# A change to a kernel

A Trainium2 kernel in raw Bass. Each change is traced through the code before it is run; then its result is given, and at the end why.

## The inputs

From the reference program:

~~~python
D_MODEL = 1024
BATCH = 1
SEQ = 256
DEPTH = 2
CONV_DIM = 512
CONV_WIDTH = 31
SB_HEADS = 8
SB_HEAD_DIM = 64
SB_DIM = SB_HEADS * SB_HEAD_DIM
SB_BLOCK = 128
GLA_HEADS = 4
GLA_DK = 128
GLA_DV = 128
GLA_KDIM = GLA_HEADS * GLA_DK
GLA_VDIM = GLA_HEADS * GLA_DV
GLA_GATE_RANK = 16
GLA_GATE_TAU = 16.0
GLA_CHUNK = 64
N_BRANCH = 3
IN_SIZES = (2 * CONV_DIM, 3 * SB_DIM, GLA_KDIM, GLA_KDIM, GLA_VDIM, GLA_VDIM, GLA_GATE_RANK, N_BRANCH * D_MODEL)
IN_COLS = 2 * CONV_DIM + 3 * SB_DIM + 2 * GLA_KDIM + 2 * GLA_VDIM + GLA_GATE_RANK + N_BRANCH * D_MODEL
D_FF = 2816
N_EXPERTS = 8
TOP_K = 2
D_FF_EXPERT = 3584
N_ADA = 6
EPS = 1e-6
kernel_name = 'hybrid_gated_conv_stickbreak_gla_moe'
_drawn_inputs = setup_inputs
def setup_inputs(seed: int = 0) -> dict:
    key = jax.random.key(seed)
    ks = iter(jax.random.split(key, 40))
    def nrm(shape, scale):
        return jax.random.normal(next(ks), shape, jnp.float32) * scale
    def gain(shape):
        return 1.0 + nrm(shape, 0.02)
    L = DEPTH
    ND = (DEPTH + 1) // 2
    NM = DEPTH // 2
    return {
        'x': nrm((BATCH, SEQ, D_MODEL), 1.0),
        'c': nrm((BATCH, D_MODEL), 1.0),
        'ada_w': nrm((L, D_MODEL, N_ADA * D_MODEL), 0.5 * D_MODEL ** -0.5),
        'ada_b': nrm((L, N_ADA * D_MODEL), 0.02),
        'mix_pre_g': gain((L, D_MODEL)),
        'mix_post_g': gain((L, D_MODEL)),
        'ffn_pre_g': gain((L, D_MODEL)),
        'ffn_post_g': gain((L, D_MODEL)),
        'w_in': nrm((L, D_MODEL, IN_COLS), D_MODEL ** -0.5),
        'gla_a2': nrm((L, GLA_GATE_RANK, GLA_KDIM), GLA_GATE_RANK ** -0.5),
        'gla_a_b': nrm((L, GLA_KDIM), 0.02),
        'conv_dw': nrm((L, CONV_WIDTH, CONV_DIM), CONV_WIDTH ** -0.5),
        'conv_dw_b': nrm((L, CONV_DIM), 0.02),
        'conv_ln_g': gain((L, CONV_DIM)),
        'conv_ln_b': nrm((L, CONV_DIM), 0.02),
        'gla_norm_g': gain((L, GLA_VDIM)),
        'w_conv_out': nrm((L, CONV_DIM, D_MODEL), CONV_DIM ** -0.5),
        'w_sb_out': nrm((L, SB_DIM, D_MODEL), SB_DIM ** -0.5),
        'w_gla_out': nrm((L, GLA_VDIM, D_MODEL), GLA_VDIM ** -0.5),
        'w_o': nrm((L, D_MODEL, D_MODEL), D_MODEL ** -0.5),
        'ffn_w_gate': nrm((ND, D_MODEL, D_FF), D_MODEL ** -0.5),
        'ffn_w_up': nrm((ND, D_MODEL, D_FF), D_MODEL ** -0.5),
        'ffn_w_down': nrm((ND, D_FF, D_MODEL), D_FF ** -0.5),
        'router_w': nrm((NM, D_MODEL, N_EXPERTS), D_MODEL ** -0.5),
        'moe_w_gate': nrm((NM, N_EXPERTS, D_MODEL, D_FF_EXPERT), D_MODEL ** -0.5),
        'moe_w_up': nrm((NM, N_EXPERTS, D_MODEL, D_FF_EXPERT), D_MODEL ** -0.5),
        'moe_w_down': nrm((NM, N_EXPERTS, D_FF_EXPERT, D_MODEL), D_FF_EXPERT ** -0.5),
    }
def setup_inputs(seed=0):
    import zlib
    import numpy as np
    out = dict(_drawn_inputs(seed))
    spreads = {}
    factors = {'mix_post_g': 2.83,
     'ffn_post_g': 4.062,
     'gla_a_b': 8.0,
     'conv_dw_b': 4.358,
     'conv_ln_g': 3.386,
     'gla_norm_g': 8.0}
    for name, (base, spread) in spreads.items():
        noise = np.random.default_rng([zlib.crc32(name.encode()), seed]).standard_normal(out[name].shape)
        drawn = base * np.exp(spread * noise) if base else spread * noise
        out[name] = __import__('jax').numpy.asarray(drawn.astype(out[name].dtype))
    for name, factor in factors.items():
        out[name] = (out[name] * factor).astype(out[name].dtype)
    return out
~~~

## The kernel

This version passes the check below. Parts that the changes do not touch are left out, as marked.

~~~python
from contextlib import ExitStack
import concourse.bass as bass
import numpy as np
from concourse import mybir
F32 = mybir.dt.float32
F32R = mybir.dt.float32r
I32 = mybir.dt.int32
U32 = mybir.dt.uint32
ALU = mybir.AluOpType
ACT = mybir.ActivationFunctionType
P = 128
D = 1024
T = 256
DEPTH = 2
KC = D // P
CONV = 512
TAPS = 31
SB_HEADS, SB_DH = 8, 64
GLA_HEADS, GLA_D = 4, 128
CH = 64
# ... lines 21 to 28 left out
LAG = 2
WBANKS = 3
# ... lines 31 to 34 left out
PAIRS = D_FF // 256
# ... lines 36 to 49 left out
    for layer in range(DEPTH):
# ... lines 51 to 67 left out
PLAN = plan()
N_UNITS = len(PLAN)
W_UNITS = [u for u in PLAN if u[0] != "ada"]
N_W = len(W_UNITS)
POS = {u: n for n, u in enumerate(PLAN)}
WPOS = {u: n for n, u in enumerate(W_UNITS)}
# ... lines 74 to 80 left out
VECS = {}
# ... lines 82 to 90 left out
A_H = A_X + 2048
A_GATES = A_H + 2048
A_Y = A_GATES + 6144
YW = TAPS - 1 + T
A_SQ = A_Y + 4 * YW
A_SK = A_SQ + 1024
A_SV = A_SK + 1024
A_GQ = A_SV + 1024
A_GK = A_GQ + 1024
A_GV = A_GK + 1024
A_GG = A_GV + 1024
A_ST = A_GG + 1024
A_CONST = A_ST + 2048
C_ID, C_ONES, C_LNEG, C_NEG = (A_CONST + P * i for i in range(4))
C_RS = A_CONST + 4 * P
C_RT = C_RS + T
C_MOD = C_RT + T
# ... lines 108 to 110 left out
C_EPS = C_DEC + 16
A_END = C_EPS + 8
def program(nc, x_t, vecs, glr_w, a2, router, stream, experts, out_t):
    with ExitStack() as ctx:
        def sb(name, shape, dt=F32):
            return ctx.enter_context(nc.sbuf_tensor(name, shape, dt))
        def sem(name):
            return ctx.enter_context(nc.semaphore(name))
# ... lines 119 to 126 left out
        bank = [ctx.enter_context(nc.psum_tensor(f"bank{i}", [P, 512], F32)) for i in range(8)]
        WB = bank[0:3]
        Z = bank[3:5]
        O = bank[5:7]
        M = bank[7]
        def area(at, *dims):
            n = int(np.prod(dims))
            v = ar[:, at:at + n]
            if len(dims) == 2:
                return v.rearrange("p (a b) -> p a b", a=dims[0])
            if len(dims) == 3:
                return v.rearrange("p (a b c) -> p a b c", a=dims[0], b=dims[1])
            return v
# ... lines 140 to 144 left out
        def f32(ap):
            return ap.bitcast(F32)
        x = area(A_X, KC, T)
        hf = area(A_H, KC, T)
        gates = area(A_GATES, 24, T)
# ... lines 150 to 153 left out
        squares = area(A_GATES + 2048, KC, T)
# ... lines 155 to 159 left out
        gq, gk, gv, gg = area(A_GQ, 4, T), area(A_GK, 4, T), area(A_GV, 2, 512), area(A_GG, 4, T)
# ... lines 161 to 167 left out
        gla_o, gla_sq, gla_rs = area(A_SK, 4, T), area(A_ST, 4, T), area(A_SQ, 4, T)
        ident, ones = area(C_ID, P), area(C_ONES, P)
        l_neg, neg = area(C_LNEG, P), area(C_NEG, P)
        rs, rt = area(C_RS, T), area(C_RT, T)
        cond = area(C_COND, KC)
        decay = area(C_DEC, 4, 4)
        eps = area(C_EPS, 8)[:, 0:1]
        def mod(layer, i):
            at = C_MOD + 80 * layer + 8 * i
            return ar[:, at:at + 8]
        SH_M, SC_M, G_M, SH_F, SC_F, G_F, A_M, P_M, A_F, P_F = range(10)
# ... lines 179 to 182 left out
        h_hi, h_lo = split_area(0, KC, T), split_area(2048, KC, T)
# ... lines 184 to 189 left out
        def bcast(row, n):
            return row.unsqueeze(1).to_broadcast([P, n, T])
        h_tok = area(A_GATES, 2 * D)
        moe_y = area(A_GATES + 2048, KC * T)
# ... lines 194 to 209 left out
        index = sb("index", [P, 2, 8], U32)
# ... lines 211 to 213 left out
        merged = area(A_H, KC, T)
        def flat(buffer):
            return buffer.rearrange("p a b -> p (a b)")[:, 0:384]
        SCATTER = (bank[2], bank[3], bank[7], bank[4])
        FB = Z + O
        ADA_TURN = (3, 6, 9)
        loaded = [sem(f"unit_loaded_{i}") for i in range(RAW)]
        hi_written = sem("hi_written")
# ... lines 222 to 236 stand in the diff
        arg_ready, att_ready, att_masked, o_ready = (sem("stick_arg_ready"), sem("stick_att_ready"),
                                                     sem("stick_att_masked"), sem("stick_o_ready"))
        o_split = sem("stick_o_split")
        la_ready, la_read, soft_ready = sem("log_a_ready"), sem("log_a_read"), sem("softplus_ready")
        cum_ready, exp_ready, dec_ready = sem("cumulated"), sem("exponentials_ready"), sem("decayed_ready")
        ke_ready, sc_ready, ke_copied, sc_copied = (sem("k_end_turned"), sem("gla_scores_ready"),
# ... lines 243 to 255 stand in the diff
        conv_taps, scans = sem("conv_taps"), sem("scans")
        htok_turned, htok_copied = sem("h_turned"), sem("h_tok_copied")
# ... lines 258 to 262 left out
        silu_done, act_done, turned = sem("silu_done"), sem("act_done"), sem("act_turned")
        ae_hi_done, ae_split = sem("act_high"), sem("act_split")
# ... lines 265 to 279 stand in the diff
        def wait_read(eng, u):
            for b, before in BANKS[u]:
                eng.wait_ge(bank_read[b], before + 1)
# ... lines 283 to 296 left out
        def _(sp):
            def load(n, value, src):
                sp.wait_ge(released, value)
                sp.dma_start(raw[:, n % RAW, :], src).then_inc(loaded[n % RAW], 16)
            for n in range(RAW):
                sp.dma_start(raw[:, n, :], stream[n]).then_inc(loaded[n], 16)
# ... lines 303 to 309 left out
            def expert_step(step, expert):
                with sp.Fori(0, EU // RAW) as q:
                    for s in range(RAW):
                        load(N_UNITS + s, step * EU + q * RAW + (N_UNITS + s - RAW + 1),
                             experts[bass.ds(expert * EU + q * RAW + s, 1), :, :].rearrange(
                                 "a p n -> p (a n)"))
# ... lines 316 to 322 stand in the diff
        def _(pool):
            pool.dma_start(ar[:, C_VEC:C_VEC + N_VEC], vecs).then_inc(vec_loaded, 16)
            pool.dma_start(x, x_t).then_inc(x_loaded, 16)
            pool.memset(neg, -1.0).then_inc(consts, 1)
            pool.memset(ones, 1.0).then_inc(consts, 1)
# ... lines 328 to 330 left out
            pool.affine_select(ident, ones, [[-1, P]], ALU.is_equal, 0.0, 0, 1).then_inc(consts, 1)
# ... lines 332 to 352 left out
            pool.wait_ge(c_split, DEPTH)
# ... lines 354 to 356 left out
            pool.affine_select(tril, ones, [[1, P]], ALU.is_gt, 0.0, 0, -1).then_inc(moe_consts, 1)
        @block.scalar
        def _(act):
            steps, norms = [0], [0]
            def link(ins):
                steps[0] += 1
                ins.then_inc(act_step, 1)
                act.wait_ge(act_step, steps[0])
            def write_hi(u):
                slot = POS[u] % RAW
                act.wait_ge(loaded[slot], 16 * (POS[u] // RAW + 1))
# ... lines 368 to 381 stand in the diff
                act.activation(to, two(bank[b]), func, scale=scale).then_inc(bank_read[b], 1)
            neg_b = area(C_DEC, 16)[:, 0:4]
            def evacuate(layer, i, u):
                if u[0] == "z" and i in (0, 2):
                    if i == 2:
                        wait_read(act, ("z", layer, 1, 0))
                    copy_unit(u, sig, ACT.Sigmoid)
                elif u[0] == "z" and 4 <= i < 10:
                    part, h = divmod(i - 4, 2)
                    to = sv[:, :, 256 * h:256 * h + 256] if part == 2 else (sq, sk)[part][:, 2 * h:2 * h + 2, :]
                    copy_unit(u, to, scale=SB_DH ** -0.5 if part == 0 else 1.0)
                elif u[0] == "z" and 10 <= i < Z_UNITS:
                    part, h = divmod(i - 10, 2)
                    to = gv[:, :, 256 * h:256 * h + 256] if part == 2 else \
                        (gq, gk, None, gg)[part][:, 2 * h:2 * h + 2, :]
                    copy_unit(u, to, scale=GLA_D ** -0.5 if part == 0 else 1.0)
                elif u[0] == "z" and i >= Z_UNITS:
# ... lines 399 to 402 left out
                        act.wait_ge(la_ready, 2 * layer + 2)
# ... lines 404 to 411 stand in the diff
                act.wait_ge(z_ready, n + 1)
# ... lines 413 to 416 left out
                link(act.activation(e, Z[hh % 2][:, 0:384], ACT.Abs))
                link(act.activation(e, e, ACT.Exp, scale=-1.0))
                act.activation(e, e, ACT.Ln, bias=1.0).then_inc(ln_ready, 1)
            def stick_att(layer, hh):
                act.wait_ge(arg_ready, layer * SB_HEADS + hh + 1)
                act.activation(flat(stick_e[hh % 2]), Z[hh % 2][:, 0:384], ACT.Exp).then_inc(att_ready, 1)
            def log_a(layer, half):
                act.wait_ge(la_ready, 2 * layer + half + 1)
                if half == 0:
                    act.wait_ge(z_ready, SB_HEADS * (layer + 1))
                for k in range(2):
                    h = 2 * half + k
                    act.activation(cum[:, h, :], M[:, T * k:T * k + T], ACT.Abs,
                                   bias=vec(layer, "gla_a_b")[:, h:h + 1]).then_inc(la_read, 1)
                    act.activation(gap[:, h, :], M[:, T * k:T * k + T], ACT.Relu,
                                   bias=neg_b[:, h:h + 1], scale=-1.0).then_inc(la_read, 1)
            def hook(layer, i):
                if i == 1:
# ... lines 435 to 447 stand in the diff
                    act.activation(glr[0:RANK, :], M[0:RANK, 0:T], ACT.Copy).then_inc(lr_copied, 1)
# ... lines 449 to 454 left out
                if i == 21:
# ... lines 456 to 458 left out
                    act.activation(cum, cum, ACT.Ln, bias=1.0).then_inc(soft_ready, 1)
                if i == 22:
                    act.wait_ge(cum_ready, layer + 1)
                    act.wait_ge(o_ready, SB_HEADS * (layer + 1))
                    act.activation(e_in, cum, ACT.Exp, scale=-1.0 / 16).then_inc(exp_ready, 1)
                    act.activation(e_out, cum, ACT.Exp, scale=1.0 / 16).then_inc(exp_ready, 1)
                    act.activation(gap, gap, ACT.Exp, scale=-1.0 / 16).then_inc(exp_ready, 1)
                if i == 24:
                    act.wait_ge(dec_ready, layer + 1)
                    for t in range(2):
                        act.wait_ge(ke_ready, 2 * layer + t + 1)
                        act.activation(ket[:, 512 * t:512 * t + 512], Z[t][:, :], ACT.Copy).then_inc(ke_copied, 1)
                    for t in range(2):
                        act.wait_ge(sc_ready, 2 * layer + t + 1)
                        act.activation(s_t[:, 512 * t:512 * t + 512], O[t][:, :], ACT.Copy).then_inc(sc_copied, 1)
                if i == 26:
                    for t in range(2):
                        act.wait_ge(go_ready, 2 * layer + t + 1)
                        act.activation(gla_o[:, 2 * t:2 * t + 2, :], two(O[t]), ACT.Copy).then_inc(go_copied, 1)
# ... lines 478 to 486 stand in the diff
                    act.wait_ge(centred, layer + 1)
# ... lines 488 to 513 stand in the diff
            for layer in range(DEPTH):
                units = mixer_units(layer)
                for i, u in enumerate(units):
                    write_hi(u)
                    if i >= LAG:
                        evacuate(layer, i - LAG, units[i - LAG])
# ... lines 520 to 529 stand in the diff
                                    act.wait_ge(ff_split, b[2] - 1)
                                copy_unit(b, silu_g[b[2] % 2], ACT.Silu)
# ... lines 532 to 538 left out
            act.activation(prob[:, :, 1], prob[:, :, 0], ACT.Exp).then_inc(exp_done, 1)
            for q in range(4):
                act.wait_ge(htok_turned, q + 1)
                act.activation(h_tok[:, 512 * q:512 * q + 512], (O[0], O[1], M, Z[1])[q][:, :],
                               ACT.Copy).then_inc(htok_copied, 1)
            def moe_hi(step, k, rounds=0):
                slot, landed, s, w = moe_unit(step, k, rounds)
                act.wait_ge(loaded[slot], landed)
                act.wait_ge(consumed, w - SPLIT)
# ... lines 548 to 567 left out
            def expert_result(step):
                act.wait_ge(sel_turned, step + 1)
                act.activation(sel_t, bank[7][:, 0:T], ACT.Copy).then_inc(ye_copied, 1)
                for half in range(2):
                    act.activation(y_e[:, 512 * half:512 * half + 512], bank[5 + half][:, :],
                                   ACT.Copy).then_inc(ye_copied, 1)
            with act.Fori(0, N_EXP) as g:
# ... lines 575 to 585 stand in the diff
            def link(ins):
                steps[0] += 1
                ins.then_inc(dve_step, 1)
                dve.wait_ge(dve_step, steps[0])
            def write_lo(u):
                w = WPOS[u]
                dve.wait_ge(hi_written, w + 1)
                dve.tensor_tensor(w_lo[SLOT[u]], raw[:, POS[u] % RAW, :], f32(w_hi[SLOT[u]]),
                                  ALU.subtract).then_inc(lo_written, 1)
                dve.wait_ge(lo_written, w + 1)
                dve.sem_inc(released, 1)
            def add_ada(u):
                _, layer, g, k = u
# ... lines 599 to 602 left out
                if k == 0:
                    if (layer, g) == (0, 1):
                        dve.wait_ge(ada_reduced, 1)
                    ins = dve.tensor_scalar(acc, w, cond[:, 0:1], None, ALU.mult)
                else:
                    ins = dve.scalar_tensor_tensor(acc, w, cond[:, k:k + 1], acc, ALU.mult, ALU.add)
# ... lines 609 to 612 left out
            def finish_mods(layer, g):
                dve.wait_ge(ada_reduced, 3 * layer + g + 1)
                at = C_MOD + 80 * layer + 16 * g
                link(dve.tensor_tensor(ar[:, at:at + 16], M[:, 16 * g:16 * g + 16],
                                       vec(layer, "ada_b")[:, 16 * g:16 * g + 16], ALU.add))
                if g == 0:
                    ins = dve.scalar_tensor_tensor(mod(layer, A_M), mod(layer, SC_M), 1.0,
                                                   vec(layer, "mix_pre_g"), ALU.add, ALU.mult)
                elif g == 1:
                    ins = dve.tensor_tensor(mod(layer, P_M), mod(layer, G_M), vec(layer, "mix_post_g"), ALU.mult)
                else:
                    link(dve.tensor_tensor(mod(layer, P_F), mod(layer, G_F), vec(layer, "ffn_post_g"), ALU.mult))
                    ins = dve.scalar_tensor_tensor(mod(layer, A_F), mod(layer, SC_F), 1.0,
                                                   vec(layer, "ffn_pre_g"), ALU.add, ALU.mult)
                ins.then_inc(mods_ready, 1)
                dve.wait_ge(mods_ready, 3 * layer + g + 1)
            def split(hi, lo, src, done, value):
# ... lines 630 to 658 stand in the diff
                dve.wait_ge(consumed, WPOS[u] + 1)
                dve.wait_ge(pad_zeroed, layer + 1)
                b, before = BANKS[u][0]
                dve.tensor_tensor(ypad[:, 2 * h:2 * h + 2, TAPS - 1:YW], two(bank[b]), sig,
                                  ALU.mult).then_inc(bank_read[b], 1)
                dve.wait_ge(bank_read[b], before + 1)
            taps_done = {}
            def taps(layer, pair, k0, k1):
                for k in range(k0, min(k1, TAPS)):
                    for c in (2 * pair, 2 * pair + 1):
                        w = vec(layer, "conv_dw")[:, TAPS * c + k:TAPS * c + k + 1]
                        src, acc = ypad[:, c, k:k + T], conv_acc[:, c, :]
                        if k == 0:
                            ins = dve.tensor_scalar(acc, src, w, vec(layer, "conv_dw_b")[:, c:c + 1],
                                                    ALU.mult, ALU.add)
                        else:
                            dve.wait_ge(conv_taps, taps_done[c])
                            ins = dve.scalar_tensor_tensor(acc, src, w, acc, ALU.mult, ALU.add)
# ... lines 677 to 704 left out
            def gla_decay(layer):
# ... lines 706 to 709 left out
                dve.tensor_tensor(e_out, gk, e_out, ALU.mult).then_inc(dec_ready, 1)
            def gla_states(layer):
                for j in range(3):
                    src = (M, Z[0], Z[1])[j]
                    dve.wait_ge(ds_ready, 3 * layer + j + 1)
                    if j == 0:
                        ins = dve.tensor_copy(states[0], src[:, :])
                        link(ins)
                    else:
                        for h in range(GLA_HEADS):
                            c = P * h
                            ins = dve.scalar_tensor_tensor(states[j][:, c:c + P], states[j - 1][:, c:c + P],
                                                           decay[:, h, j:j + 1], src[:, c:c + P],
                                                           ALU.mult, ALU.add)
# ... lines 724 to 730 stand in the diff
                                                  ALU.mult, ALU.mult))
            def merge(layer, i, u):
                _, _, b, half = u
                dve.wait_ge(consumed, WPOS[u] + 1)
                if half == 0:
                    dve.wait_ge(gates_ready, 3 * layer + 1 + (1, 0, 2).index(b))
                if i == 30:
                    dve.wait_ge(cv_silu, 4 * (layer + 1))
                for j in range(2):
                    q = 2 * half + j
                    bk, before = BANKS[u][j]
# ... lines 742 to 758 stand in the diff
                    finish_mods(0, 2)
# ... lines 760 to 780 left out
                if i == 27:
                    gla_scale(layer)
                    dve.wait_ge(mean_copied, layer + 1)
# ... lines 784 to 803 stand in the diff
                for v in order:
# ... lines 805 to 808 left out
            for layer in range(DEPTH):
                units = mixer_units(layer)
# ... lines 811 to 815 left out
                if layer == 0:
                    for i, u in enumerate(FFN_UNITS):
# ... lines 818 to 820 left out
                        if i >= LAG and FFN_UNITS[i - LAG][0] == "up":
# ... lines 822 to 825 left out
                            bk, before = BANKS[b][0]
# ... lines 827 to 944 left out
        def _(pe):
            norms = [0]
# ... lines 947 to 949 left out
            def reduce_mods(layer, g):
                pe.wait_ge(ada_summed, 3 * layer + g + 1)
                acc = ada_acc[layer, g]
                for c in range(16):
# ... lines 954 to 980 stand in the diff
                out = two(bank[BANKS[u][0][0]])
                for t in range(2):
                    for k in range(KC):
                        for n, (w, high) in enumerate(parts(u, s)):
                            mm = pe.matmul(out[:, t, :], (hi if high else lo)[:, k, P * t:P * t + P],
                                           w[:, 256 * k:256 * k + 256],
                                           start=(k == 0 and n == 0), stop=(k == KC - 1 and n == 2))
                mm.then_inc(consumed, 1)
# ... lines 989 to 1012 left out
            def stick_z(layer, hh):
# ... lines 1014 to 1018 left out
                pe.matmul(Z[hh % 2][:, T:T + P], k[:, P:T], q[:, P:T], start=False, stop=False,
                          skip_group_check=True).then_inc(z_ready, 1)
            def stick_sum(layer, hh):
# ... lines 1022 to 1025 left out
                pe.matmul(z[:, T:T + P], l_neg, s[:, T:T + P], start=False, stop=True,
                          skip_group_check=True).then_inc(arg_ready, 1)
            def stick_o(layer, hh):
# ... lines 1029 to 1033 left out
                out = O[c % 2][p:p + 64, :]
                pe.matmul(out[:, 0:T], sv[:, 0, 64 * hh:64 * hh + 64], e[:, 0:T], start=True, stop=False,
                          skip_group_check=True)
                pe.matmul(out[:, P:T], sv[:, 1, 64 * hh:64 * hh + 64], e[:, T:T + P], start=False, stop=True,
# ... lines 1038 to 1044 stand in the diff
                mm.then_inc(lr_ready, 1)
            def log_a(layer, half):
                if half:
# ... lines 1048 to 1138 left out
            for layer in range(DEPTH):
                if layer == 0:
                    pe.wait_ge(mods_ready, 1)
                else:
                    pe.wait_ge(mods_ready, 6)
                    norm_sums()
# ... lines 1145 to 1152 stand in the diff
                        if b == 0:
# ... lines 1154 to 1172 stand in the diff
                            if u == ("gate", 0, t, 0):
                                if g:
# ... lines 1175 to 1177 left out
            pe.wait_ge(h_ready, 4 * KC)
# ... lines 1179 to 1183 left out
            for q in range(4):
                t, half = divmod(q, 2)
# ... lines 1186 to 1275 left out
            def tile(step, r, rounds, t, first):
# ... lines 1277 to 1281 left out
                down(step, k + 4, 1 - odd, 0, t - 1, first=first, rounds=rounds)
                turn(step, odd, t)
                down(step, k + 5, 1 - odd, 1, t - 1, rounds=rounds)
# ... lines 1285 to 1287 left out
            turn_selection()
# ... lines 1289 to 1299 stand in the diff
        return v.reshape(-1, P).T
    vecs = []
    for layer in range(DEPTH):
        for name in VECS:
            if name == "conv_dw":
                w = f[name][layer].reshape(TAPS, 4, P)
                vecs.append(w.transpose(2, 1, 0).reshape(P, 4 * TAPS))
# ... lines 1307 to 1314 left out
    for n, (kind, layer, a, b) in enumerate(PLAN):
# ... lines 1316 to 1369 left out
~~~

## The check

Each version is built for the chip and then run in the instruction-level simulator with its race detector on. The run must end, and the outputs must be finite and agree with the reference within bounds. A version can fail by a data race, a semaphore race, a deadlock, NaN or inf, wrong values, a read of memory that it has not written, or a refusal by the build. The simulator fills memory that was never written with NaN and refuses most reads of bytes that still belong to an earlier tile.

## Change 1, to the kernel above

~~~diff
--- before.py
+++ after.py
@@ -222,15 +222,15 @@
         lo_written = sem("lo_written")
         released = sem("raw_slot_released")
         consumed = sem("unit_consumed")
-        bank_read = [sem(f"bank_read_{i}") for i in range(WBANKS)]
+        bank_read = [sem(f"bank_read_{i}") for i in range(7)]
         x_loaded, vec_loaded, lr_loaded = sem("x_loaded"), sem("vectors_loaded"), sem("low_rank_loaded")
         router_loaded = sem("router_loaded")
         consts, pad_zeroed = sem("constants_written"), sem("pad_zeroed")
         cond_ready = sem("cond_ready")
         ada_summed, ada_reduced, mods_ready = sem("ada_summed"), sem("ada_reduced"), sem("mods_ready")
         dve_step, act_step, pool_step = sem("dve_step"), sem("act_step"), sem("pool_step")
-        norm_squares, norm_sum, norm_rs = sem("norm_squares"), sem("norm_sum"), sem("norm_rs")
-        h_ready, h_split = sem("h_ready"), sem("h_split")
+        norm_squares, norm_sum, norm_root = sem("norm_squares"), sem("norm_sum"), sem("norm_root")
+        h_scaled, h_ready, h_split = sem("h_scaled"), sem("h_ready"), sem("h_split")
         lr_ready, lr_copied = sem("low_rank_ready"), sem("low_rank_copied")
         z_ready, ln_ready, sp_ready, sp_masked = (sem("stick_z_ready"), sem("stick_ln_ready"),
                                                   sem("stick_sp_ready"), sem("stick_sp_masked"))
@@ -243,13 +243,14 @@
                                                     sem("k_end_copied"), sem("gla_scores_copied"))
         sc_masked, ds_ready, st_ready = sem("gla_scores_masked"), sem("d_state_ready"), sem("states_ready")
         go_ready, go_copied, gs_ready = sem("gla_o_ready"), sem("gla_o_copied"), sem("gla_sums_ready")
-        gr_ready = sem("gla_rs_ready")
+        gr_ready = sem("gla_roots_ready")
         conv_done, mean_ready, mean_copied, centred = (sem("conv_done"), sem("conv_mean_ready"),
                                                        sem("conv_mean_copied"), sem("conv_centred"))
-        cv_squared, var_ready, cv_rs, cv_scaled = (sem("conv_squared"), sem("conv_var_ready"),
-                                                   sem("conv_rs_ready"), sem("conv_scaled"))
+        cv_squared, var_ready, cv_root, cv_scaled = (sem("conv_squared"), sem("conv_var_ready"),
+                                                   sem("conv_root_ready"), sem("conv_scaled"))
         cv_silu, gg_silu, gates_ready = sem("conv_silu_ready"), sem("gg_silu_ready"), sem("gates_ready")
         a_split, c_split, s_split = sem("conv_split"), sem("gla_split"), sem("merged_split")
+        merged_pair, merged_hi = sem("merged_pair"), sem("merged_high")
         y_copied, x_updated = sem("y_copied"), sem("x_updated")
         ff_split, down_copied = sem("ffn_split"), sem("ffn_down_copied")
         stored = sem("output_stored")
@@ -265,15 +266,23 @@
         ye_copied, scattered, moe_added = sem("expert_y_copied"), sem("scattered"), sem("moe_added")
         sel_zeroed, sel_w_ready = sem("selection_zeroed"), sem("weighted_selection_ready")
         block = ctx.enter_context(nc.Block())
-        BANKS = {}
-        uses = 0
-        for u in W_UNITS:
-            BANKS[u] = []
-            for _ in range({"out": 2, "down": 0}.get(u[0], 1)):
-                BANKS[u].append((uses % WBANKS, uses // WBANKS))
-                uses += 1
         def mixer_units(layer):
             return [u for u in W_UNITS if u[1] == layer and u[0] in ("z", "out", "wo")]
+        def mixer_place(u):
+            return mixer_units(u[1]).index(u)
+        BANKS = {}
+        used = [0] * 7
+        turn_of = 0
+        for u in W_UNITS:
+            if u[0] == "out" and mixer_place(u) % 3 != 1:
+                at = (5, 6) if mixer_place(u) % 3 == 0 else (3, 4)
+            else:
+                n = {"out": 2, "down": 0}.get(u[0], 1)
+                at = [(turn_of + j) % WBANKS for j in range(n)]
+                turn_of += n
+            BANKS[u] = [(b, used[b]) for b in at]
+            for b in at:
+                used[b] += 1
         FFN_UNITS = [u for u in W_UNITS if u[0] in ("gate", "up", "down")]
         def two(ap):
             return ap.rearrange("p (a b) -> p a b", a=2)
@@ -316,7 +325,7 @@
             with sp.Fori(0, N_EXP) as g:
                 expert_step(g, g)
             over_steps(sp, expert_step)
-            sp.wait_ge(x_updated, 2 * DEPTH)
+            sp.wait_ge(x_updated, 2 * DEPTH * KC)
             sp.dma_start(out_t, x).then_inc(stored, 16)
             sp.wait_ge(stored, 16)
         @block.gpsimd
@@ -368,14 +377,31 @@
                 if FREED[u]:
                     act.wait_ge(consumed, FREED[u])
                 act.activation(w_hi[SLOT[u]], raw[:, slot, :], ACT.Copy).then_inc(hi_written, 1)
-            def rsqrt(to, tmp, sums, n, done):
-                link(act.activation(tmp, sums, ACT.Ln, bias=eps, scale=1.0 / n))
-                act.activation(to, tmp, ACT.Exp, scale=-0.5).then_inc(done, 1)
-            def norm(src):
+            def root(to, sums, n, done):
+                act.activation(to, sums, ACT.Sqrt, bias=eps, scale=1.0 / n).then_inc(done, 1)
+            def norm():
                 norms[0] += 1
-                act.activation(squares, src, ACT.Square).then_inc(norm_squares, 1)
                 act.wait_ge(norm_sum, norms[0])
-                rsqrt(rs, rt, M[:, 0:T], D, norm_rs)
+                root(rt, M[:, 0:T], D, norm_root)
+            def norm_x(updates):
+                for q in range(4):
+                    if updates:
+                        act.wait_ge(x_updated, KC * (updates - 1) + 2 * q + 2)
+                    act.activation(squares[:, 2 * q:2 * q + 2, :], x[:, 2 * q:2 * q + 2, :],
+                                   ACT.Square).then_inc(norm_squares, 1)
+                norm()
+            def shift(layer, b, count, split_too=True):
+                for c in range(KC):
+                    act.wait_ge(h_scaled, KC * (count - 1) + c + 1)
+                    bias = mod(layer, b)[:, c:c + 1]
+                    if split_too:
+                        act.activation(h_hi[:, c, :], hf[:, c, :], ACT.Identity, bias=bias)
+                    act.activation(hf[:, c, :], hf[:, c, :], ACT.Identity, bias=bias).then_inc(h_ready, 1)
+            def merged_high(layer, half):
+                for q in (2 * half, 2 * half + 1):
+                    act.wait_ge(merged_pair, 4 * layer + q + 1)
+                    act.activation(h_hi[:, 2 * q:2 * q + 2, :], merged[:, 2 * q:2 * q + 2, :],
+                                   ACT.Copy).then_inc(merged_hi, 1)
             def copy_unit(u, to, func=ACT.Copy, scale=1.0):
                 act.wait_ge(consumed, WPOS[u] + 1)
                 b = BANKS[u][0][0]
@@ -404,8 +430,12 @@
                     copy_unit(u, gates[:, 2 * j:2 * j + 2, :])
                 elif u[0] == "wo":
                     if i == 36:
-                        act.wait_ge(s_split, layer + 1)
-                    copy_unit(u, y[:, 2 * (i - 36):2 * (i - 36) + 2, :])
+                        act.wait_ge(s_split, 4 * (layer + 1))
+                    q = i - 36
+                    act.wait_ge(consumed, WPOS[u] + 1)
+                    act.activation(squares[:, 2 * q:2 * q + 2, :], two(bank[BANKS[u][0][0]]),
+                                   ACT.Square).then_inc(norm_squares, 1)
+                    copy_unit(u, y[:, 2 * q:2 * q + 2, :])
             def stick_ln(layer, hh):
                 n = layer * SB_HEADS + hh
                 e = flat(stick_e[hh % 2])
@@ -435,13 +465,15 @@
                     if layer:
                         act.wait_ge(consumed, WPOS[FFN_UNITS[-1]] + 1)
                         for q in range(4):
+                            act.activation(squares[:, 2 * q:2 * q + 2, :], two(FB[q]),
+                                           ACT.Square).then_inc(norm_squares, 1)
+                        for q in range(4):
                             act.activation(y[:, 2 * q:2 * q + 2, :], two(FB[q]), ACT.Copy).then_inc(down_copied, 1)
-                        act.wait_ge(down_copied, 4)
-                        norm(y)
-                        act.wait_ge(x_updated, 2 * layer)
+                        norm()
                     else:
                         act.wait_ge(x_loaded, 16)
-                    norm(x)
+                    norm_x(2 * layer)
+                    shift(layer, SH_M, 2 * layer + 1)
                     act.activation(neg_b, vec(layer, "gla_a_b"), ACT.Copy, scale=-1.0).then_inc(lr_copied, 1)
                 if i == 2:
                     act.wait_ge(lr_ready, layer + 1)
@@ -478,9 +510,8 @@
                         act.activation(gla_sq[:, 2 * t:2 * t + 2, :], two(O[t]), ACT.Square).then_inc(go_copied, 1)
                 if i == 27:
                     act.wait_ge(gs_ready, 2 * (layer + 1))
-                    link(act.activation(gla_sq[:, 0:2, :], two(M), ACT.Ln, bias=eps, scale=1.0 / GLA_D))
-                    link(act.activation(gla_sq[:, 2:4, :], two(Z[0]), ACT.Ln, bias=eps, scale=1.0 / GLA_D))
-                    act.activation(gla_rs, gla_sq, ACT.Exp, scale=-0.5).then_inc(gr_ready, 1)
+                    root(gla_sq[:, 0:2, :], two(M), GLA_D, gr_ready)
+                    root(gla_sq[:, 2:4, :], two(Z[0]), GLA_D, gr_ready)
                     act.wait_ge(mean_ready, layer + 1)
                     act.activation(rt, Z[1][:, 0:T], ACT.Copy, scale=1.0 / CONV).then_inc(mean_copied, 1)
                 if i == 28:
@@ -488,26 +519,27 @@
                     act.activation(conv_tmp, conv_acc, ACT.Square).then_inc(cv_squared, 1)
                 if i == 29:
                     act.wait_ge(var_ready, layer + 1)
-                    rsqrt(rs, rt, Z[1][:, 0:T], CONV, cv_rs)
+                    root(rt, Z[1][:, 0:T], CONV, cv_root)
                 if i == 30:
-                    act.activation(gg, gg, ACT.Silu).then_inc(gg_silu, 1)
                     act.wait_ge(cv_scaled, layer + 1)
                     for c in range(4):
                         act.activation(conv_tmp[:, c, :], conv_acc[:, c, :], ACT.Silu,
                                        bias=vec(layer, "conv_ln_b")[:, c:c + 1],
                                        scale=vec(layer, "conv_ln_g")[:, c:c + 1]).then_inc(cv_silu, 1)
+                    act.activation(gg, gg, ACT.Silu).then_inc(gg_silu, 1)
                 if i == 31:
                     for j in range(3):
                         wait_read(act, ("z", layer, Z_UNITS + G_UNITS - 1 - j, 0))
-                    for b in (1, 0, 2):
-                        g = gates[:, 8 * b:8 * b + 8, :]
-                        act.activation(g, g, ACT.Sigmoid).then_inc(gates_ready, 1)
+                if i in (31, 32, 34):
+                    b = {31: 1, 32: 0, 34: 2}[i]
+                    g = gates[:, 8 * b:8 * b + 8, :]
+                    act.activation(g, g, ACT.Sigmoid).then_inc(gates_ready, 1)
+                if i in (36, 37):
+                    merged_high(layer, i - 36)
             def mixer_norms(layer):
-                for j in range(3):
-                    wait_read(act, ("wo", layer, 3 - j, 0))
-                norm(y)
-                act.wait_ge(x_updated, 2 * layer + 1)
-                norm(x)
+                norm()
+                norm_x(2 * layer + 1)
+                shift(layer, SH_F, 2 * layer + 2, split_too=(layer == 0))
             act.wait_ge(vec_loaded, 16)
             act.activation(cond, ar[:, C_VEC + DEPTH * V_LAYER:C_VEC + N_VEC], ACT.Silu).then_inc(cond_ready, 1)
             act.wait_ge(consts, 5)
@@ -520,10 +552,10 @@
                     hook(layer, i)
                 if layer == 0:
                     for i, u in enumerate(FFN_UNITS):
-                        write_hi(u)
                         if i < LAG:
                             evacuate(layer, 38 + i, units[38 + i])
-                        else:
+                        write_hi(u)
+                        if i >= LAG:
                             b = FFN_UNITS[i - LAG]
                             if b[0] == "gate":
                                 if b[2] >= 2:
@@ -575,11 +607,11 @@
                 expert_step(g, g)
             n_steps = over_steps(act, expert_step)
             expert_result(n_steps)
-            norms[0] += 1
-            act.wait_ge(moe_added, n_steps * 4 + 4)
-            act.activation(area(A_SQ, 2048), moe_y, ACT.Square).then_inc(norm_squares, 1)
-            act.wait_ge(norm_sum, norms[0])
-            rsqrt(rs, rt, M[:, 0:T], D, norm_rs)
+            for p in range(4):
+                act.wait_ge(moe_added, n_steps * 4 + p + 1)
+                act.activation(area(A_SQ + 512 * p, 512), moe_y[:, 512 * p:512 * p + 512],
+                               ACT.Square).then_inc(norm_squares, 1)
+            norm()
         @block.vector
         def _(dve):
             steps, norms = [0], [0]
@@ -630,29 +662,32 @@
                 link(dve.tensor_copy(hi, src))
                 dve.tensor_tensor(lo, src, f32(hi), ALU.subtract).then_inc(done, 1)
                 dve.wait_ge(done, value)
-            def norm_in(layer, a, b, split_too=True):
+            def reciprocal_rms():
                 norms[0] += 1
-                dve.wait_ge(norm_rs, norms[0])
-                link(dve.tensor_tensor(hf, x, bcast(rs, KC), ALU.mult))
-                for c in range(KC):
-                    ins = dve.tensor_scalar(hf[:, c, :], hf[:, c, :], mod(layer, a)[:, c:c + 1],
-                                            mod(layer, b)[:, c:c + 1], ALU.mult, ALU.add)
-                    ins.then_inc(h_ready, 1)
-                count = (2 * layer + (a == A_F) + 1)
-                dve.wait_ge(h_ready, KC * count)
-                if split_too:
-                    split(h_hi, h_lo, hf, h_split, count)
-            def norm_out(src, layer, p, value):
-                norms[0] += 1
-                dve.wait_ge(norm_rs, norms[0])
-                link(dve.tensor_tensor(src, src, bcast(rs, KC), ALU.mult))
-                for c in range(KC):
-                    ins = dve.scalar_tensor_tensor(x[:, c, :], src[:, c, :], mod(layer, p)[:, c:c + 1],
-                                                   x[:, c, :], ALU.mult, ALU.add)
-                    if c < KC - 1:
-                        link(ins)
-                ins.then_inc(x_updated, 1)
-                dve.wait_ge(x_updated, value)
+                dve.wait_ge(norm_root, norms[0])
+                link(dve.reciprocal(rs, rt))
+            def norm_in(layer, a, count, split_too=True):
+                reciprocal_rms()
+                for c in range(KC + 2):
+                    if c < KC:
+                        dve.scalar_tensor_tensor(hf[:, c, :], x[:, c, :], mod(layer, a)[:, c:c + 1], rs,
+                                                 ALU.mult, ALU.mult).then_inc(h_scaled, 1)
+                    if c >= 2 and split_too:
+                        dve.wait_ge(h_ready, KC * (count - 1) + c - 1)
+                        dve.tensor_tensor(h_lo[:, c - 2, :], hf[:, c - 2, :], f32(h_hi[:, c - 2, :]),
+                                          ALU.subtract).then_inc(h_split, 1)
+            def norm_out(src, layer, p, count):
+                reciprocal_rms()
+                for c in range(KC + 1):
+                    if c < KC:
+                        steps[0] += 1
+                        dve.scalar_tensor_tensor(src[:, c, :], src[:, c, :], mod(layer, p)[:, c:c + 1], rs,
+                                                 ALU.mult, ALU.mult).then_inc(dve_step, 1)
+                    if c:
+                        dve.wait_ge(dve_step, steps[0] - (c < KC))
+                        dve.tensor_tensor(x[:, c - 1, :], x[:, c - 1, :], src[:, c - 1, :],
+                                          ALU.add).then_inc(x_updated, 1)
+                dve.wait_ge(x_updated, KC * count)
             def glu(layer, h):
                 u = ("z", layer, 2 * h + 1, 0)
                 wait_read(dve, ("z", layer, 2 * h, 0))
@@ -724,7 +759,8 @@
                             link(ins)
                 dve.sem_inc(st_ready, 1)
             def gla_scale(layer):
-                dve.wait_ge(gr_ready, layer + 1)
+                dve.wait_ge(gr_ready, 2 * (layer + 1))
+                link(dve.reciprocal(gla_rs, gla_sq))
                 for h in range(GLA_HEADS):
                     link(dve.scalar_tensor_tensor(gla_o[:, h, :], gla_o[:, h, :],
                                                   vec(layer, "gla_norm_g")[:, h:h + 1], gla_rs[:, h, :],
@@ -742,17 +778,28 @@
                     g = gates[:, 8 * b + 2 * q:8 * b + 2 * q + 2, :]
                     to = merged[:, 2 * q:2 * q + 2, :] if b == 1 else g
                     dve.tensor_tensor(to, two(bank[bk]), g, ALU.mult).then_inc(bank_read[bk], 1)
+                if b == 1:
+                    for bk, before in BANKS[u]:
+                        dve.wait_ge(bank_read[bk], before + 1)
+                    return
+                for j in range(2):
+                    q = 2 * half + j
+                    bk, before = BANKS[u][j]
                     dve.wait_ge(bank_read[bk], before + 1)
-                    if b != 1:
-                        link(dve.tensor_tensor(merged[:, 2 * q:2 * q + 2, :], merged[:, 2 * q:2 * q + 2, :],
-                                               g, ALU.add))
+                    m = merged[:, 2 * q:2 * q + 2, :]
+                    ins = dve.tensor_tensor(m, m, gates[:, 8 * b + 2 * q:8 * b + 2 * q + 2, :], ALU.add)
+                    if b == 2:
+                        ins.then_inc(merged_pair, 1)
+                    else:
+                        link(ins)
             def hook(layer, i):
                 if i == 1:
                     if layer == 0:
                         finish_mods(0, 0)
                     else:
+                        dve.wait_ge(down_copied, 4)
                         norm_out(y, 0, P_F, 2 * layer)
-                    norm_in(layer, A_M, SH_M)
+                    norm_in(layer, A_M, 2 * layer + 1)
                 if layer == 0 and i == 12:
                     finish_mods(0, 1)
                 if layer == 0 and i == 19:
@@ -784,20 +831,26 @@
                     dve.tensor_tensor(conv_acc, conv_acc, bcast(rt, 4), ALU.subtract).then_inc(centred, 1)
                 if i == 29:
                     dve.wait_ge(centred, layer + 1)
-                    dve.wait_ge(cv_rs, layer + 1)
+                    dve.wait_ge(cv_root, layer + 1)
+                    link(dve.reciprocal(rs, rt))
                     dve.tensor_tensor(conv_acc, conv_acc, bcast(rs, 4), ALU.mult).then_inc(cv_scaled, 1)
                 if i == 30:
                     dve.wait_ge(cv_silu, 4 * (layer + 1))
                     split(br_hi[0], br_lo[0], conv_tmp, a_split, layer + 1)
-                if i == 31:
+                if i == 32:
                     dve.wait_ge(gg_silu, layer + 1)
                     link(dve.tensor_tensor(gla_o, gla_o, gg, ALU.mult))
                     split(br_hi[2], br_lo[2], gla_o, c_split, layer + 1)
-                if i == 37:
-                    split(h_hi, h_lo, merged, s_split, layer + 1)
+                if i in (36, 37):
+                    for q in (2 * i - 72, 2 * i - 71):
+                        dve.wait_ge(merged_hi, 4 * layer + q + 1)
+                        dve.tensor_tensor(h_lo[:, 2 * q:2 * q + 2, :], merged[:, 2 * q:2 * q + 2, :],
+                                          f32(h_hi[:, 2 * q:2 * q + 2, :]), ALU.subtract).then_inc(s_split, 1)
             def mixer_norms(layer):
+                for j in range(4):
+                    wait_read(dve, ("wo", layer, j, 0))
                 norm_out(y, layer, P_M, 2 * layer + 1)
-                norm_in(layer, A_F, SH_F, split_too=(layer == 0))
+                norm_in(layer, A_F, 2 * layer + 2, split_too=(layer == 0))
             dve.wait_ge(cond_ready, 1)
             order = iter(PLAN)
             def take(u):
@@ -954,27 +1007,33 @@
                     mm = pe.matmul(M[:, 16 * g + c:16 * g + c + 1], acc[:, P * c:P * c + P], ones[:, 0:1],
                                    start=True, stop=True)
                 mm.then_inc(ada_reduced, 1)
-            def norm_sums():
-                norms[0] += 1
-                pe.wait_ge(norm_squares, norms[0])
-                for c in range(KC):
-                    mm = pe.matmul(M[:, 0:T], ones, squares[:, c, :], start=(c == 0), stop=(c == KC - 1))
-                mm.then_inc(norm_sum, 1)
+            def norm_sums(first=0, last=4, squares=squares):
+                for q in range(first, last):
+                    pe.wait_ge(norm_squares, 4 * norms[0] + q + 1)
+                    for c in (2 * q, 2 * q + 1):
+                        mm = pe.matmul(M[:, 0:T], ones, squares[:, c, :], start=(c == 0), stop=(c == KC - 1),
+                                       skip_group_check=True)
+                if last == 4:
+                    mm.then_inc(norm_sum, 1)
+                    norms[0] += 1
             def begin(u):
                 pe.wait_ge(lo_written, WPOS[u] + 1)
                 for b, before in BANKS[u]:
                     if before:
                         pe.wait_ge(bank_read[b], before)
                 return SLOT[u]
-            def project(u, hi, lo):
+            def project(u, hi, lo, ready=None, before=0, chunks=1):
                 s = begin(u)
                 out = two(bank[BANKS[u][0][0]])
-                for c in range(2):
-                    for k in range(KC):
+                for k in range(KC):
+                    if ready is not None:
+                        pe.wait_ge(ready, before + k // chunks + 1)
+                    for c in range(2):
                         for n, (w, high) in enumerate(parts(u, s)):
                             mm = pe.matmul(out[:, c, :], w[:, 256 * k + P * c:256 * k + P * c + P],
                                            (hi if high else lo)[:, k, :],
-                                           start=(k == 0 and n == 0), stop=(k == KC - 1 and n == 2))
+                                           start=(k == 0 and n == 0 and c == 0),
+                                           stop=(k == KC - 1 and n == 2), skip_group_check=True)
                 mm.then_inc(consumed, 1)
             def project_tokens(u, hi, lo):
                 s = begin(u)
@@ -1038,7 +1097,7 @@
                           skip_group_check=True).then_inc(o_ready, 1)
             def low_rank(layer):
                 pe.wait_ge(lr_loaded, 32 * (layer + 1))
-                pe.wait_ge(norm_rs, norms[0])
+                pe.wait_ge(norm_root, norms[0])
                 for k in range(KC):
                     mm = pe.matmul(M[0:RANK, 0:T], wglr[:, k, :], hf[:, k, :], start=(k == 0),
                                    stop=(k == KC - 1))
@@ -1145,8 +1204,8 @@
                 norm_sums()
                 for i, u in enumerate(mixer_units(layer)):
                     if i == 0:
-                        pe.wait_ge(h_split, 2 * layer + 1)
-                    if u[0] == "z":
+                        project(u, h_hi, h_lo, h_split, 2 * layer * KC)
+                    elif u[0] == "z":
                         (project_tokens if z_columns()[u[2]][1] else project)(u, h_hi, h_lo)
                     elif u[0] == "out":
                         b = u[2]
@@ -1154,19 +1213,24 @@
                             pe.wait_ge(a_split, layer + 1)
                         if b == 2:
                             pe.wait_ge(c_split, layer + 1)
+                        if i == 32:
+                            pe.wait_ge(cv_root, layer + 1)
                         project_branch(u, br_hi[b], br_lo[b])
+                    elif u[2] == 0:
+                        project(u, h_hi, h_lo, s_split, 4 * layer, 2)
                     else:
-                        if u[2] == 0:
-                            pe.wait_ge(s_split, layer + 1)
                         project(u, h_hi, h_lo)
                     hook(layer, i)
-                norm_sums()
+                    if i == 38:
+                        norm_sums(0, 1)
+                norm_sums(1, 4)
                 norm_sums()
                 if layer == 0:
-                    pe.wait_ge(h_split, 2)
-                    for u in FFN_UNITS:
+                    for i, u in enumerate(FFN_UNITS):
                         if u[0] == "down":
                             project_down(u)
+                        elif i == 0:
+                            project(u, h_hi, h_lo, h_split, KC)
                         else:
                             project(u, h_hi, h_lo)
                         for g, t in enumerate(ADA_TURN):
@@ -1289,11 +1353,7 @@
             with pe.Fori(0, N_EXP) as g:
                 expert_step(g, g)
             scatter(over_steps(pe, expert_step))
-            norms[0] += 1
-            pe.wait_ge(norm_squares, norms[0])
-            for c in range(KC):
-                mm = pe.matmul(M[:, 0:T], ones, area(A_SQ, KC, T)[:, c, :], start=(c == 0), stop=(c == KC - 1))
-            mm.then_inc(norm_sum, 1)
+            norm_sums(squares=area(A_SQ, KC, T))
 def lay_out(inputs):
     f = {k: np.asarray(v) for k, v in inputs.items()}
     def channels(v):
~~~

### Trace

1. The hunks, in order.
   - Semaphores: `bank_read` goes from 3 to 7. `norm_rs` becomes `norm_root` and `cv_rs` becomes `cv_root`. `h_scaled`, `merged_pair` and `merged_hi` are new.
   - `BANKS`: "out" units at places 30/33 go to banks 5,6 and 32/35 to banks 3,4; 31/34 stay in the WB rotation.
   - SP's final wait becomes `2 * DEPTH * KC`.
   - ACT: `root` (Sqrt into `rt`), squares by quarter, `shift` writing `h_hi` and `hf`, `merged_high`, "wo" squares read from PSUM, squares read from FB, Sigmoids at hooks 31/32/34, evacuation before `write_hi` in the FFN, final squares by quarter.
   - DVE: `reciprocal`, pipelined `norm_in`/`norm_out`, reordered `merge`, the gla split moved to hook 32, `h_lo` at hooks 36/37.
   - PE: `norm_sums` by quarter, `project` k-major with one start, new waits.

2. Places. z has 4+6+8 units and the gates 12, so z is 0-29, out 30-35, wo 36-39. Branch order is 1,0,2. With 30 turns used, unit 31 gets banks 0,1, unit 34 gets 2,0, and wo gets 1,2,0,1. Bank 0 for unit 34 needs merge(31), which DVE does at trip 33. Wo unit 37 on bank 2 needs merge(34), at trip 36. No unit needs a read that is issued only after its own `write_lo`.

3. Does unit 30 overwrite O while ACT still reads it? `before` is 0 in layer 0, so `begin` gives no wait. ACT copies and squares O with `go_copied`, and PE's gla sums consume `gla_sq`; that PE wait is in left-out lines. Printed lines do show that ACT waits `gs_ready`, which PE raises itself, before `root(..., gr_ready)`. The sums read `gla_sq`, which ACT's squares write, and no printed line suggests PE issues them unordered. Unit 33 waits `bank_read[5] >= 1`, from merge(30).

4. Unit 32 takes Z. ACT reads Z[0] at hook 27 and Z[1] at hooks 27 and 29. `pe.wait_ge(cv_root, layer + 1)` covers the last Z[1] read. The Z[0] read raises `gr_ready`, DVE waits it in `gla_scale`, then raises `centred`, and ACT waits that before the work leading to `cv_root`. Closed. Could it hang? `a_split`, which branch 0 already needs, lies behind `cv_root`, so the new wait asks for nothing later.

5. Later users of Z and O: FFN down writes FB without a bank wait. Wo unit 36 must see `s_split` reach 4*(layer+1), which follows every merge, and the merges have waited on their `bank_read`. PE is past that point before any down unit. In layer 1, ACT's FB squares precede its FB copies. DVE waits `down_copied` 4 before `norm_out`, and PE's next work on h waits on `h_split` from that chain.

6. `project`: only k=0, n=0, c=0 starts. The Trainium skill's PSUM page says a start clears the bits of the whole 2 KiB bank on the quadrants written. Both halves lie in one bank on 128 partitions, so c=1's first matmul overwrites and its later ones add. c=1 never starts, so c=0's partial sums keep their bits. Values are right.

7. `norm_in` against `shift`. DVE issues h_scaled 1, 2, 3, then waits `h_ready` base+1 at c=2; ACT needs only h_scaled base+1 for that. At c=9 DVE waits base+8, all scaled chunks being issued. No cycle. Bases by count 1..4 are 0, 8, 16, 24 on both sides. h_split totals 8, 16, 24; PE's bases are 0 (layer 0), 8 (`KC`, FFN) and 16 (layer 1). PE's `h_ready >= 4*KC` = 32 still holds.

8. `h_hi[:, c, :]` is written by an activation with no semaphore, and DVE reads it after the next activation's `h_ready`. Is the first write complete then? The skill's PSUM page calls the ScalarE queue strict FIFO, and the second activation carries the increment on its completion. The Trainium skill warns that issue without a semaphore does not make a same-engine read-after-write safe, but this is not one: the second reads `hf`, not `h_hi`. The cross-engine reader relies on in-order completion of two adjacent, equal-sized ACT instructions. This is the thinnest ordering in the change; no printed line breaks it.

9. `norm_out`: at c=1, steps is n+2 and the wait is n+1, so chunk 0 is scaled; at c=8 the wait is n+8. `x_updated` is 8 per call, 32 at the end, matching SP. ACT's `norm_x(updates)` waits 8*(updates-1)+2q+2 for updates 1, 2, 3. `norm_in` follows the full wait `KC * count`.

10. Norm counts: ACT raises `norm_squares` four times for each norm (x, wo, FB, final). PE waits 4*norms+q+1 and advances `norms` only when last is 4, so (0,1) and (1,4) make one norm. Is M free at unit 38? Its earlier reader, the root at hook 27, is ordered through `gr_ready`, DVE and `s_split`. `squares` is the branch 1 gates; merges 30/31 read them before `s_split` completes, and ACT waits `4 * (layer + 1)` before its first wo square. `norm_x` overwrites squares only after `norm_sum`.

11. `rt`/`rs`: ACT's hook 29 root overwrites `rt` after waiting `centred` at hook 28, and DVE's subtraction read `rt` before that. The reciprocal is linked before `rs` is used. In the mixer norms, x_updated comes after the reciprocal read `rt`. `gla_scale` waits 2*(layer+1), both roots.

12. Merge: branch 1 waits both bank reads; branch 0 links its adds; branch 2 raises `merged_pair` four times a layer. ACT hook 36 waits pairs 1,2 from merge(34) at DVE trip 36, then DVE hook 36 waits `merged_hi` 1,2. Trip 37 gives 3,4. Neither engine waits for a later trip of the other. Gates: merge(34) needs the third Sigmoid, at ACT hook 34. `h_hi` is rewritten once unit 34 is consumed, after all z units. Whether `br_hi[2]`, still read by unit 35, shares that area is in left-out lines; the printed split of branch 0 at hook 30 has no wait on gate unit 29, which argues for separate areas.

13. DVE's `wait_read` over four wo units covers the y reads. The final MoE quarters wait `moe_added` n_steps*4+p+1; the producing order is left out. Left-out pool waits are not guessed.

14. No fault found. Riskiest new accesses are the unsignalled `h_hi` write, closed by FIFO completion behind the following `h_ready` activation, and unit 32's use of Z, closed by `pe.wait_ge(cv_root, layer + 1)`. The forecast is a pass, with residual risk in left-out overlaps.

Verdict before the run: it passes the check (chance of passing: 73 in 100).

### Result

The version failed with a data race.

~~~text
PsumBankConflict: PSUM bank conflict (core 0): DVE READ(bank7) and the earlier PE WRITE(bank7) both use PSUM bank 7, partitions 0-31, and nothing orders them: the earlier instruction is PE instruction #10357 and engine DVE is only synchronized with PE instructions through #10353.
Prior Instruction I-11834 :  PE Matmult out=[dt.float32@bank7_set:[[512, 128], [1, 256]]] in=[dt.float32@arena_set+11640:[[22272, 128], [1, 256]], dt.float32@arena_set+20728:[[22272, 128], [1, 128]]] start_tensor_calc=False stop_tensor_calc=False tile_size=(128, 128) tile_position=(0, 0) 
Current Instruction I-4289 : DVE TensorTensor wait:S[scattered]>=R[DVE_tmp_4286] out=[dt.float32@arena_set+7168:[[22272, 128], [1, 512]]] in=[dt.float32@arena_set+7168:[[22272, 128], [1, 512]], dt.float32@bank7_set:[[512, 128], [1, 512]]] op=AluOpType.add  update:S[moe_added]++1
~~~

## Trying a fix

The message sets PE's matmul #10357 into `bank7` against a later DVE add that reads `bank7`. Taking `A_X` as 0, the matmul's input 11640 is `A_SQ` 11384 plus 256, chunk 1 of the final squares. DVE's 7168 is `moe_y` 6144 plus 1024, quarter 2, which `SCATTER` keeps in `bank[7]`, also `M`. DVE knows PE only through #10353. The change lets ACT square quarter 0 at `moe_added` `n_steps * 4 + 1`, and `norm_sums` starts writing `M` on that first square, before the third add has read it. The old code waited for all four adds. The first square must wait for the third add. Raising ACT's wait suffices, since PE waits for `norm_squares`; the last quarter can keep its own count. Printed uses of `M` by the other norms show no such slip.

~~~diff
--- before.py
+++ after.py
@@ -609,5 +609,5 @@
             expert_result(n_steps)
             for p in range(4):
-                act.wait_ge(moe_added, n_steps * 4 + p + 1)
+                act.wait_ge(moe_added, n_steps * 4 + max(p + 1, 3))
                 act.activation(area(A_SQ + 512 * p, 512), moe_y[:, 512 * p:512 * p + 512],
                                ACT.Square).then_inc(norm_squares, 1)
~~~

The third `moe_added` increment follows DVE's read of bank 7; ACT waits for it before any final square, and PE writes `M` only after the first square, so the chain is closed. The adds never wait for a square, so no cycle forms. The wait reuses an expression that already builds. What remains is the left-out scatter, whose last reads might share the `A_SQ` area with early squares, and any fault in the final `norm_out` that the first one hid. Chance of passing: 83 in 100.

The patched version passed the check.

The pass confirms that holding the first final square for the third add closes the race; the patched version was not run on a chip. The patch cures the fault and keeps the squares by quarter. It gives up the overlap of the first two squares with the adds up to the third, although only PE's write needed the wait. A wait on `moe_added` in PE before the last `norm_sums` was another place. "The adds never wait for a square" rests on left-out DVE lines, and so does the order of the adds, by which the third increment is the one that follows the read of bank 7.

## Why change 1 failed

PE may write a PSUM bank only after every other engine has finished reading it on the partition quadrants written; an add of an earlier quarter says nothing of a later quarter's bank. Before the change, the single wait for all the adds protected these lines. A chip can be harmed: the c=0 start can overwrite an unread sum, and the Trainium skill's PSUM page makes overlapping PE writes and VectorE reads of one bank and quadrant a hardware error.

The trace in hindsight. Step 10 went wrong. It listed "final" among the norms and asked "Is M free at unit 38?", but never asked whether M was free at the tail. Step 13 then passed over the spot: "The final MoE quarters wait `moe_added` n_steps*4+p+1; the producing order is left out."

The assumption was that weakening that wait only concerned the bytes of `moe_y`. `M = bank[7]`, the `SCATTER` line and the new wait in the diff were all printed, and they were enough to raise the question.

Step 8, which the runs did not fault, takes strict FIFO order in ScalarE's queue to mean that an unsignalled write has landed when the next instruction signals, and step 14 calls that access closed. The patched version keeps that `h_hi` access; its effect on a chip was not run. Step 14's verdict of no fault fell with step 10.

To carry over. When one wait for a whole group is split into per-part waits, list every buffer and PSUM bank the old wait protected, and check whether the consumer's output bank still holds a later part unread.
